# A change to a kernel

A Trainium2 kernel in raw Bass. Each change is traced through the code before it is run; then its result is given, and at the end why.

## The inputs

From the reference program:

~~~python
D_MODEL = 1024
BATCH = 1
SEQ = 256
DEPTH = 1
NSA_HEADS = 8
NSA_KV_HEADS = 2
NSA_GROUP = NSA_HEADS // NSA_KV_HEADS
NSA_HEAD_DIM = 128
CMP_BLOCK = 32
CMP_STRIDE = 16
CMP_HIDDEN = 256
SEL_BLOCK = 64
SEL_TOPK = 16
WINDOW = 512
NSA_Q_BLOCK = 64
MLA_HEADS = 8
MLA_Q_RANK = 384
MLA_KV_RANK = 256
MLA_NOPE_DIM = 128
MLA_ROPE_DIM = 64
MLA_QK_DIM = MLA_NOPE_DIM + MLA_ROPE_DIM
MLA_V_DIM = 128
MLA_Q_BLOCK = 128
D_FF = 2816
CONV_WIDTH = 3
ROPE_THETA = 10000.0
NORM_EPS = 1e-6
NEG_INF = -1e30
SEL_FORCE = 1e9
W_NSA_Q = NSA_HEADS * NSA_HEAD_DIM
W_NSA_KV = NSA_KV_HEADS * NSA_HEAD_DIM
IN_SPLITS = (W_NSA_Q,
             W_NSA_KV, W_NSA_KV,
             W_NSA_KV, W_NSA_KV,
             W_NSA_KV, W_NSA_KV,
             3 * NSA_HEADS,
             MLA_Q_RANK, MLA_KV_RANK,
             MLA_ROPE_DIM,
             2 * D_MODEL)
IN_WIDTH = sum(IN_SPLITS)
IN_OFFSETS = tuple(int(v) for v in np.cumsum(IN_SPLITS)[:-1])
DEPTH_2 = 2
N_ODD = DEPTH_2 // 2
def setup_inputs(seed=0):
    out = dict(first_inputs(seed))
    for name, value in second_inputs(seed + 1).items():
        if name != "x":
            out[name + "_2"] = value
    return out
def setup_inputs(seed=0):
    import zlib
    import numpy as np
    out = dict(_drawn_inputs(seed))
    spreads = {}
    factors = {'attn_norm': 7.677,
     'nsa_q_norm': 8.0,
     'nsa_kc_norm': 8.0,
     'nsa_ks_norm': 8.0,
     'nsa_kw_norm': 8.0,
     'cmp_k_pe': 3.802,
     'mla_cq_norm': 8.0,
     'mla_ckv_norm': 8.0,
     'mla_q_norm': 8.0,
     'mla_k_norm': 8.0,
     'b_conv': 39.477,
     'b_pw1_2': 52.765,
     'ln_b_2': 121.58,
     'b_pw2_2': 71.248,
     'ffn_norm': 8.0,
     'cmp_v_pe': 2.955,
     'norm_mix_pre_2': 11.499,
     'norm_mix_post_2': 27.969,
     'norm_ffn_pre_2': 13.598,
     'norm_ffn_post_2': 27.461,
     'b_dw_2': 34.159,
     'ln_g_2': 40.904,
     'b_forget_2': 8.0}
    for name, (base, spread) in spreads.items():
        noise = np.random.default_rng([zlib.crc32(name.encode()), seed]).standard_normal(out[name].shape)
        drawn = base * np.exp(spread * noise) if base else spread * noise
        out[name] = __import__('jax').numpy.asarray(drawn.astype(out[name].dtype))
    for name, factor in factors.items():
        out[name] = (out[name] * factor).astype(out[name].dtype)
    return out
~~~

## The kernel

This version passes the check below. Parts that the changes do not touch are left out, as marked.

~~~python
import numpy as np
import concourse.bass as bass
from concourse import mybir
F32 = mybir.dt.float32
F32R = mybir.dt.float32r
ACT = mybir.ActivationFunctionType
ALU = mybir.AluOpType
AX = mybir.AxisListType.X
D, S = 1024, 256
NF = 22
NEG = -1e30
EPS = 1e-6
def _param_table():
    names = [("attn_norm", 8), ("ffn_norm", 8), ("b_ada", 48), ("c", 8), ("nsa_q_norm", 1), ("nsa_kc_norm", 1),
             ("nsa_ks_norm", 1), ("nsa_kw_norm", 1), ("q_sw", 1), ("ks_sw", 1), ("kw_sw", 1),
# ... lines 16 to 22 stand in the diff
        out[n] = (at, k)
        at += k
    return out, at
PT_, NPAR = _param_table()
CT_ = {}
NCON = 0
for _n, _k in [("ident", 128), ("ones_lo", 128), ("ones_hi", 128), ("perm64", 128), ("perm32", 128),
               ("cos", 256), ("sin", 256), ("cosr", 256), ("sinr", 256), ("mask2", 256), ("tri", 256),
# ... lines 31 to 36 stand in the diff
    "uq": [(3, 512)] * 3, "ukv": [(2, 1024)] * 2, "wo": [(8, 256)] * 4,
    "up": [(8, 256)] * 22, "down": [(8, 256), (8, 256), (6, 256)] * 4,
    "win2": [(8, 256)] * 12, "wf2": [(8, 8)], "wout2": [(8, 256)] * 4,
    "f0": [(8, 256)] * 22, "g0": [(8, 256), (8, 256), (6, 256)] * 4,
    "pw1": [(8, 256)] * 8, "pw2": [(8, 256)] * 4,
# ... lines 42 to 85 left out
    def hit(self, *key):
        self.n += self.step
        assert self.value.setdefault(key, self.n) == self.n, key
        return self.sem
class Count:
    def _op(self, *a, **k):
# ... lines 92 to 98 stand in the diff
    def take(self, reader):
        self.i = (self.i + 1) % len(self.bufs)
        old, self.free[self.i] = self.free[self.i], reader
        return self.bufs[self.i], old
# ... lines 103 to 108 left out
def build(nc, ins, out):
    place = [-(-nc.sbuf_base // 64) * 64]
    def sb(name, shape, dt=F32):
        n = 4
        for k in shape[1:]:
            n *= k
        at, place[0] = place[0], place[0] + -(-n // 32) * 32
        return nc.alloc_sbuf_tensor_at(name, shape, dt, offset=at)
    def pair(name, nch):
        return sb(name + "_h", [128, nch, 256], F32R), sb(name + "_l", [128, nch, 256], F32R)
    par, con = sb("par_sb", [128, NPAR]), sb("con_sb", [128, NCON])
    X = sb("X", [128, 8, 256])
    ones, epst = sb("ones", [128, 128]), sb("epst", [128, 8])
# ... lines 122 to 124 left out
    H = pair("H", 8)
    sqt = [sb(f"sq{i}", [128, 512]) for i in range(2)]
    rst = [sb(f"rst{i}", [128, 512]) for i in range(2)]
    tm = [sb(f"tm{i}", [128, 512]) for i in range(4)]
# ... lines 129 to 136 left out
    place[0] = phase
# ... lines 138 to 147 left out
    place[0] = late
# ... lines 149 to 153 left out
    place[0] = attn
# ... lines 155 to 159 left out
    place[0] = attn
# ... lines 161 to 163 left out
            [sb(f"soft{i}", [128, 8]) for i in range(3)])
    ptc = [rst[1][:, 0:256], rst[1][:, 256:512]]
    place[0] = phase
    Mt = sb("Mt", [128, 8, 256])
# ... lines 168 to 173 stand in the diff
    fv = sb("fv", [128, 2, 8, 128])
    lf, lt1, lt2 = sb("lf", [128, 2, 8]), sb("lt1", [128, 2, 8]), sb("lt2", [128, 2, 8])
    ctok = sb("ctok", [128, 2, 8])
    nlb = [sb(f"nlb{i}", [128, 2, 128]) for i in range(2)]
    soft_f = ([sb(f"P{i}", [128, 384])[:] for i in range(3)], [sb(f"PT{i}", [128, 384])[:] for i in range(2)],
              [sb(f"smf{i}", [128, 8]) for i in range(3)])
# ... lines 180 to 191 stand in the diff
    def sig(name, step=1):
        s = Sig(nc.alloc_semaphore(name), step)
        sigs.append(s)
        return s
    par_in, x_in, con_in, cw2_in = (sig(n, 16) for n in ("par_in", "x_in", "con_in", "cw2_in"))
    raw_in = [sig(f"raw_in{r}", 16) for r in range(NR)]
    stored = sig("stored", 16)
    w_hi, w_lo, unit = sig("w_hi"), sig("w_lo"), sig("unit")
    const_set, c_exp, c_silu = sig("const_set"), sig("c_exp"), sig("c_silu")
    ada_sum, ada_row, ada_col, mod_set = sig("ada_sum"), sig("ada_row"), sig("ada_col"), sig("mod_set")
    sq_set, stat, rs_ln, rs = sig("sq_set"), sig("stat"), sig("rs_ln"), sig("rs")
    n_mul, n_hi, n_lo = sig("n_mul"), sig("n_hi"), sig("n_lo")
    zeroed, tab_set = sig("zeroed"), sig("tab_set")
# ... lines 205 to 211 left out
    m_sq, m_stat, m_nope, m_rope = sig("m_sq"), sig("m_stat"), sig("m_nope"), sig("m_rope")
    gt_exp, gt_set = sig("gt_exp"), sig("gt_set")
    cmp_sc, cmp_max, cmp_p, cmp_w = sig("cmp_sc"), sig("cmp_max"), sig("cmp_p"), sig("cmp_w")
    score, smax, sneg, sexp, snorm = sig("score"), sig("smax"), sig("sneg"), sig("sexp"), sig("snorm")
    turned, t_copy, pv, o_set = sig("turned"), sig("t_copy"), sig("pv"), sig("o_set")
    x_dve, x_pool, mt_mul = sig("x_dve"), sig("x_pool"), sig("mt_mul")
    u_id, u_conv, u_silu, u_mul, u_rn = sig("u_id"), sig("u_conv"), sig("u_silu"), sig("u_mul"), sig("u_rn")
# ... lines 219 to 227 stand in the diff
    def cc(name, a=0, b=None):
        o, k = CT_[name]
        return con[:, o + a:o + (k if b is None else b)]
    def v2(t):
        return t.rearrange("p (k t) -> p k t", t=256)
    def bc2(t, n=2):
        return t.unsqueeze(1).to_broadcast([128, n, 256])
# ... lines 235 to 245 left out
    def parts(key):
        _, nk, w = off[key]
        return nk, w, ((0, (nk + 1) // 2 * w), ((nk + 1) // 2 * w, nk * w))
    def split_hi(act, key):
        j = SAT[key]
        for half, (a, b) in enumerate(parts(key)[2]):
# ... lines 252 to 255 left out
            act.activation(whi[j % NS][:, a:b], raw_of(key)[:, a:b], ACT.Copy).then_inc(w_hi.hit(key, half), 1)
    def split_lo(dve, key):
        j = SAT[key]
        for half, (a, b) in enumerate(parts(key)[2]):
            dve.wait_ge(*w_hi(key, half))
            dve.tensor_tensor(wlo[j % NS][:, a:b], raw_of(key)[:, a:b], whi[j % NS][:, a:b].bitcast(F32),
                              ALU.subtract).then_inc(w_lo.hit(key, half), 1)
# ... lines 263 to 271 left out
    G, M = Ring(banks[0:3]), Ring(banks[3:7])
    where = Places(banks[0])
    bank7 = [()]
    def mm_fm(pe, key, act, ready, bank, col, k0=0, start=True, stop=True, by_k=False, done=None, k_range=None,
              m_range=(0, 1)):
        nk, w, _ = parts(key)
# ... lines 278 to 283 left out
        for n, (m, kt) in enumerate(steps):
# ... lines 285 to 290 left out
            for i, (a, b) in enumerate(PR):
                ins_ = pe.matmul(bank[:, m * 256:(m + 1) * 256], wt[a][:, kt * w + col + m * 128:kt * w + col + m * 128 + 128],
                                 act[b][:, k0 + kt, :], start=kt == 0 and i == 0 and start and (m == 0 or not fold),
                                 stop=kt == nk - 1 and i == 2 and stop, skip_group_check=fold)
            if n == len(steps) - 1 and done:
                ins_.then_inc(done, 1)
    def mm_tm(pe, key, act, ready, bank, col, width, done):
        nk, w, _ = parts(key)
        j = SAT[key]
        wt = (whi[j % NS], wlo[j % NS])
        for t in range(2):
            for kt in range(nk):
# ... lines 303 to 306 left out
                for i, (a, b) in enumerate(PR):
                    ins_ = pe.matmul(bank[:, t * width:(t + 1) * width], act[b][:, kt, t * 128:(t + 1) * 128],
                                     wt[a][:, kt * w + col:kt * w + col + width], start=kt == 0 and i == 0,
                                     stop=kt == nk - 1 and i == 2)
        ins_.then_inc(done, 1)
# ... lines 312 to 315 left out
    sq_ring, zt_ring, rst_ring, tm_ring = Ring(sqt), Ring(zts), Ring(rst), Ring(tm)
    def square(act, src, st, p, ready, n=512, bias=None):
        buf, old = sq_ring.take(stat(st, p))
        if old:
            act.wait_ge(*old)
        if ready:
            act.wait_ge(*ready)
        where["sq", st, p] = buf
        act.activation(buf[:, 0:n], src, ACT.Square).then_inc(sq_set.hit(st, p), 1)
    def stat_pe(pe, st, p, src, n, first, last, ready, reader=None):
        pe.wait_ge(*ready)
        if first and bank7[0]:
            pe.wait_ge(*bank7[0])
        for j in range(n):
            ins_ = pe.matmul(banks[7][:, 0:256], ones[:], src[:, j * 256:(j + 1) * 256], start=first and j == 0,
                             stop=last and j == n - 1)
        ins_.then_inc(stat.hit(st, p), 1)
        if last:
            bank7[0] = reader or rs_ln(st)
    def rstd(act, st, ready, dim, src, to, n=256, eps=0, free=()):
        act.wait_ge(*ready)
        if free:
            act.wait_ge(*free)
        act.activation(to[:, 0:n], src, ACT.Ln, bias=epst[:, eps:eps + 1], scale=1.0 / dim).then_inc(rs_ln.hit(st), 1)
        act.wait_ge(*rs_ln(st))
        act.activation(to[:, 0:n], to[:, 0:n], ACT.Exp, scale=-0.5).then_inc(rs.hit(st), 1)
    def temp(dve, key, reader):
        buf, old = tm_ring.take(reader)
        if old:
            dve.wait_ge(*old)
        where[key] = buf
        return buf
# ... lines 348 to 351 left out
    def norm_hi(act, gen, k, to, add=None, used=()):
# ... lines 353 to 360 left out
    def norm_lo(dve, gen, k, to, add=None):
        dve.wait_ge(*n_hi(gen, k))
        x = where["tm", gen, k]
        if add is None:
            dve.tensor_tensor(to[1][:, k, :], x[:, 0:256], to[0][:, k, :].bitcast(F32),
                              ALU.subtract).then_inc(n_lo.hit(gen, k), 1)
        else:
            dve.scalar_tensor_tensor(out=to[1][:, k, :], in0=x[:, 0:256], scalar=add,
                                     in1=to[0][:, k, :].bitcast(F32), op0=ALU.add,
                                     op1=ALU.subtract).then_inc(n_lo.hit(gen, k), 1)
    def ada_mm_pe(pe, u):
        b, old = G.take(ada_row(u))
# ... lines 373 to 379 left out
        for kt in range(8):
            ins_ = pe.matmul(b[0:1, 0:256], cs[:, kt:kt + 1], r[:, kt * 256:kt * 256 + 256], start=kt == 0, stop=kt == 7)
        ins_.then_inc(unit.hit("ada", u), 1)
    def ada_row_act(act, u):
# ... lines 384 to 386 left out
        act.activation(rows[u % 4][0:1, :], where["ada", u][0:1, 0:256], ACT.Copy).then_inc(ada_row.hit(u), 1)
# ... lines 388 to 390 left out
        b, old = G.take(mod_set(u))
# ... lines 392 to 413 left out
    def ada_sums_pe(pe, u):
        b, old = G.take(mod_set(u))
# ... lines 416 to 420 left out
        for m in range(2):
            for j in range(2):
                ins_ = pe.matmul(b[:, m:m + 1], x[:, j * 256 + m * 128:j * 256 + m * 128 + 128], ones[:, 0:1], start=j == 0,
                                 stop=j == 1)
        ins_.then_inc(ada_col.hit(u), 1)
# ... lines 426 to 439 left out
        b, old = G.take(z_copy("kc"))
# ... lines 441 to 451 left out
    def head_act(act):
        act.preload_act_table_set("natural_log_exp_and_others")
        act.wait_ge(*par_in())
        act.activation(ce[:], pc("c", 0, 8), ACT.Exp, scale=-1.0).then_inc(c_exp.hit(), 1)
# ... lines 456 to 469 left out
    def tail_dve(dve, j):
# ... lines 471 to 473 left out
        dve.scalar_tensor_tensor(out=gmod[:, 2 * j:2 * j + 2], in0=mod[:, 8 + 2 * j:10 + 2 * j], scalar=1.0,
                                 in1=pc("attn_norm", 2 * j, 2), op0=ALU.add, op1=ALU.mult).then_inc(n_mul.hit("g", j), 1)
        if j == 0:
            dve.wait_ge(*rs("x0"))
        dve.wait_ge(*n_mul("g", j))
        for k in (2 * j, 2 * j + 1):
            norm_mul(dve, "A", k, X, gmod[:, k:k + 1], rst[0])
        for k in (2 * j, 2 * j + 1):
            norm_lo(dve, "A", k, H, add=mod[:, k:k + 1])
# ... lines 483 to 488 stand in the diff
        dve.tensor_scalar(ce[:], ce[:], 1.0, None, ALU.add).then_inc(c_silu.hit(0), 1)
        dve.wait_ge(*c_silu(0))
        dve.reciprocal(ce[:], ce[:]).then_inc(c_silu.hit(1), 1)
        dve.wait_ge(*c_silu(1))
        dve.tensor_tensor(cs[:], pc("c", 0, 8), ce[:], ALU.mult).then_inc(c_silu.hit(2), 1)
# ... lines 494 to 506 left out
    def head_copy_act(act, name, key):
        b = where[key]
        buf, old = zt_ring.take(rope_set(name))
# ... lines 510 to 513 left out
        act.activation(buf[:], b[:], ACT.Copy).then_inc(z_copy.hit(name), 1)
# ... lines 515 to 520 left out
    def head_pe2(pe, name):
        pm, old = M.take(rope_b(name))
# ... lines 523 to 526 left out
        pe.matmul(pm[:], cc("perm64"), where["z", name][:], start=True, stop=True).then_inc(perm_done.hit(name), 1)
# ... lines 528 to 535 left out
        buf, old = rst_ring.take(rope_set(name))
        where["r", name] = buf
        rstd(act, name, ones_done(name), 128, where["sm", name][:], buf, n=512, free=old)
    def rope_dve(dve, name, z, zs, C, S_, dst, n, r=None):
        a, b = (v2(temp(dve, ("rope", i, name), rope_set(name))[:])[:, 0:n, :] for i in range(2))
        dve.tensor_tensor(a, z, bc2(C, n), ALU.mult).then_inc(rope_a.hit(name), 1)
        dve.wait_ge(*perm_done(name))
        dve.tensor_tensor(b, zs, bc2(S_, n), ALU.mult).then_inc(rope_b.hit(name), 1)
# ... lines 544 to 546 left out
        else:
            dve.tensor_tensor(a, a, b, ALU.add).then_inc(rope_ab.hit(name), 1)
            dve.wait_ge(*rope_ab(name))
            dve.wait_ge(*rs(name))
            dve.tensor_tensor(dst, a, r, ALU.mult).then_inc(rope_set.hit(name), 1)
    def head_dve2(dve, name):
        dve.wait_ge(*z_copy(name))
        if name == "kc":
            dve.wait_ge(*con_in())
            C, S_ = cc("cos"), cc("sin")
        else:
            t = tabs["q" if name[0] == "q" else name]
            dve.wait_ge(*tab_set("q" if name[0] == "q" else name))
            C, S_ = t[0][:], t[1][:]
        rope_dve(dve, name, v2(where["z", name][:]), v2(where["pm", name][:]), C, S_, DST[name], 2,
                 None if name == "kc" else v2(where["r", name][:]))
    def cmp_pe(pe, nm, ui):
# ... lines 564 to 567 left out
        key = (nm + "1", ui)
        pe.wait_ge(*raw_ready(key))
        for j in range(8):
            jj = ui * 8 + j
            ins_ = pe.matmul(banks[7][0:30, 0:256], xb[kv][:, jj, :], raw_of(key)[:, j * 256:j * 256 + 256], start=jj == 0,
                             stop=jj == 31)
        ins_.then_inc(unit.hit(*key), 1)
        if ui == 3:
            bank7[0] = cmp_row(kv)
    def cmp_row_act(act, kv):
        act.wait_ge(*unit(("ck1", "cv1")[kv], 3))
        act.activation(hrow[kv][:], banks[7][0:30, 0:256], ACT.Copy).then_inc(cmp_row.hit(kv), 1)
    def hidden_pe(pe, kv):
        b, old = M.take(cmp_hid(kv, 2))
# ... lines 582 to 586 left out
        pe.transpose(b[:, 32:62], hrow[kv][:, 128:256], cc("ident")[0:30, 0:30]).then_inc(cmp_turn.hit(kv), 1)
    def hid_z(kv):
        return where["hid", kv][:, 0:64].rearrange("p (m n) -> p m n", n=32)[:, :, 0:30]
    def hidden_act(act, kv):
        act.wait_ge(*cmp_turn(kv))
        act.activation(hid[2 * kv + 1][:], hid_z(kv), ACT.Exp, scale=-1.0).then_inc(cmp_exp.hit(kv), 1)
# ... lines 593 to 601 left out
        b, old = G.take(cmp_set("k"))
# ... lines 603 to 610 left out
        buf, old = sq_ring.take(ones_done("kcmp"))
# ... lines 612 to 617 left out
        sm, old = M.take(rs_ln("kcmp"))
# ... lines 619 to 624 left out
        buf, old = rst_ring.take(cmp_set("k"))
# ... lines 626 to 629 left out
        dve.scalar_tensor_tensor(out=kcn[:], in0=where["key"][:, 0:30], scalar=pc("nsa_kc_norm"),
                                 in1=where["r", "kcmp"][:, 0:30], op0=ALU.mult, op1=ALU.mult).then_inc(cmp_set.hit("k"), 1)
    def value_pe(pe):
        b, old = G.take(cmp_set("v"))
# ... lines 634 to 637 left out
        for g in range(2):
            for m in range(2):
                ins_ = pe.matmul(b[0:15, g * 128:(g + 1) * 128], hid[2][:, m, g * 15:(g + 1) * 15],
# ... lines 641 to 647 left out
    def gemm_pe(pe, key, act, ready, reader, by_k=False):
        b, old = G.take(reader)
        if old:
            pe.wait_ge(*old)
        where[key] = b
        mm_fm(pe, key, act, ready, b, 0, by_k=by_k, done=unit.hit(*key))
# ... lines 654 to 708 left out
    def windows_pool(pool, kv, pe_):
        for g in range(2):
            for jj in range(2):
# ... lines 712 to 714 left out
                ins_ = pool.tensor_tensor(dst, src, pb, ALU.add)
# ... lines 716 to 732 left out
        for n, key, k0, m in (("vs", ("win", 8), 0, 3), ("vw", ("win", 9), 3, 2)):
# ... lines 734 to 740 left out
        b, old = G.take(gt_exp())
# ... lines 742 to 745 left out
        pm, old = M.take(rope_b("kr"))
# ... lines 747 to 758 left out
        for half in range(4):
# ... lines 760 to 773 left out
        for half in range(4):
# ... lines 775 to 781 left out
    def mla_stat_pe(pe, n, p, rsq, ones2):
        sm, old = M.take(rs_ln(n, p))
# ... lines 784 to 787 left out
        sq = where["msq", n, p]
        for j in range(2):
            pe.matmul(sm[:, j * 256:j * 256 + 256], ones[:], sq[:, j * 256:j * 256 + 256], start=True, stop=False)
            ins_ = pe.matmul(sm[:, j * 256:j * 256 + 256], cc(ones2[j]), rsq, start=False, stop=True)
        ins_.then_inc(m_stat.hit(n, p), 1)
    def mla_sq_act(act, n, p, nope):
        buf, old = sq_ring.take(m_stat(n, p))
# ... lines 795 to 799 left out
        buf, old = rst_ring.take(m_rope(n, p))
        where["r", n, p] = buf
        key = (n, p)
# ... lines 803 to 808 left out
    def latent_act(act):
# ... lines 810 to 813 left out
        for n, key, dst, lat, k0, m in (("vs", ("win", 8), vs, cqn, 0, 3), ("vw", ("win", 9), vw, ckvn, 3, 2)):
# ... lines 815 to 826 left out
        act.activation(gtmp[:], where["wg", 0][:, 0:48].rearrange("p (t g) -> p t g", g=24), ACT.Exp,
                       scale=-1.0).then_inc(gt_exp.hit(), 1)
# ... lines 829 to 837 left out
        for half in range(4):
# ... lines 839 to 851 left out
        for half in range(4):
# ... lines 853 to 862 left out
        for n, key, lat, k0, m, gn in (("vs", ("win", 8), cqn, 0, 3, "mla_cq_norm"),
                                       ("vw", ("win", 9), ckvn, 3, 2, "mla_ckv_norm")):
# ... lines 865 to 885 left out
        for half in range(4):
# ... lines 887 to 890 left out
        for half in range(4):
# ... lines 892 to 897 left out
        key = ("mq", p)
# ... lines 899 to 932 left out
        def __init__(self, name, lhs, rhs, vals, scale, gate=None, mask=None, start=True, stop=True, cmp=None, done=None):
# ... lines 934 to 1114 left out
        free = list(M.free)
# ... lines 1116 to 1187 left out
        dve.tensor_scalar(mod[:, 16:24], mod[:, 16:24], 0.5, None, ALU.mult).then_inc(mod_set.hit("half"), 1)
# ... lines 1189 to 1193 left out
        b, old = G.take(reader)
        if old:
            pe.wait_ge(*old)
        where[name, c] = b
# ... lines 1198 to 1228 left out
        buf, old = rst_ring.take(n_mul(gen, 7))
# ... lines 1230 to 1244 left out
    def up_act(act):
        act.wait_ge(*mod_set(19))
        norm8_act(act, "F", "wo", adds=lambda k: mod[:, 24 + k:25 + k], used=unit("wo", 3))
        for c in range(NF):
# ... lines 1249 to 1255 left out
            for m in range(2):
                act.activation(w[:, m, :], z[:, m, :], ACT.Identity, bias=pc("b_conv", 2 * c + m),
                               scale=pc("w_conv", (2 * c + m) * 3 + 2)).then_inc(u_id.hit(c, m), 1)
# ... lines 1259 to 1276 left out
        dve.tensor_tensor(gl[1][:, c, :], where["tm", n, c][:, 0:256], gl[0][:, c, :].bitcast(F32), ALU.subtract).then_inc(
            g_lo.hit(n, c), 1)
# ... lines 1279 to 1339 left out
    def project_act(act, name, nk3=False, bias=None, free=()):
        act.preload_act_table_set("natural_log_exp_and_others")
        for c in range(4):
            last = (name, 3 * c + 2) if nk3 else (name, c)
# ... lines 1344 to 1375 left out
        buf, old = rst_ring.take(mt_mul(name, 7))
# ... lines 1377 to 1446 left out
        key = ("win2", i)
# ... lines 1448 to 1455 left out
    def fox_act(act, i):
        key = ("win2", i)
# ... lines 1458 to 1468 left out
        else:
            if i == 8:
                act.wait_ge(*zeroed("fk"))
            for m in range(2):
                for e in range(2):
                    rw = slice(64 * e, 64 * e + 64)
                    ins_ = act.activation(fk[rw, 2 * (k + m) + e, :], b[rw, m * 256:(m + 1) * 256], ACT.Copy)
            ins_.then_inc(ev_act.hit("fk", i - 8), 1)
    def fox_dve(dve, i):
        key = ("win2", i)
# ... lines 1479 to 1486 left out
        else:
# ... lines 1488 to 1490 left out
            for e in range(2):
                src = z.rearrange("p t (a e d) -> p t a e d", e=2, d=64)[:, :, :, e, :]
                dst = fv[:, :, h0:h0 + 4, :].rearrange("p t (a e) d -> p t a e d", e=2)[:, :, :, e, 64 * e:64 * e + 64]
                for t in range(2):
                    ins_ = dve.tensor_copy(dst[:, t], src[:, t])
# ... lines 1496 to 1499 left out
        dve.tensor_scalar(x, gct[:, kk, :], pc("short", kk * 3 + 2), None, ALU.mult).then_inc(f_conv.hit(kk, 0), 1)
        for s in (1, 2):
            dve.wait_ge(*f_conv(kk, s - 1))
            dve.scalar_tensor_tensor(out=x[:, s:256], in0=gct[:, kk, 0:256 - s], scalar=pc("short", kk * 3 + 2 - s),
                                     in1=x[:, s:256], op0=ALU.mult, op1=ALU.add).then_inc(f_conv.hit(kk, s), 1)
# ... lines 1505 to 1522 left out
    def mask_pe(pe, h):
        if not 0 <= h < 8:
            return
        b, old = G.take(f_mask(h))
# ... lines 1527 to 1532 left out
        pe.matmul(b[:, 128:256], n2[:, 1, :], cc("tri", 0, 128), start=False, stop=True, skip_group_check=True).then_inc(
            f_cum.hit(h), 1)
    def mix0_pe(pe):
        for i in range(6, 12):
            fox_pe(pe, i)
        b, old = G.take(f_lf(0))
# ... lines 1539 to 1543 left out
        b, old = M.take(f_one("ct"))
# ... lines 1545 to 1550 left out
        pe.matmul(b[:, 8:16], cc("tri", 0, 128), lf[:, 1, :], start=False, stop=True).then_inc(f_cum.hit("ct"), 1)
# ... lines 1552 to 1556 left out
        free = list(M.free)
# ... lines 1558 to 1560 left out
    def mix0_act(act):
# ... lines 1562 to 1568 left out
        act.activation(lt2[:], lt2[:], ACT.Exp, scale=-1.0).then_inc(f_one.hit("exp"), 1)
        act.wait_ge(*f_lf(1))
        act.activation(lt2[:], lt2[:], ACT.Ln).then_inc(f_one.hit("ln"), 1)
        fox_act(act, 0)
        act.wait_ge(*f_cum("ct"))
        act.activation(ctok[:], where["ct"][:, 0:16].rearrange("p (t h) -> p t h", t=2), ACT.Copy).then_inc(f_one.hit("ct"), 1)
        def done(j):
# ... lines 1576 to 1580 left out
            act.activation(buf[:, 0:256], OB[:, 0:256], ACT.Copy).then_inc(ev_act.hit("fox", p), 1)
            where["yx", p] = buf
            act.wait_ge(*ev_act("fox", p))
            act.activation(yc[0][:, 4 + p, :], buf[:, 0:256], ACT.Copy).then_inc(n_hi.hit("Y", 4 + p), 1)
# ... lines 1585 to 1591 left out
    def mix0_dve(dve):
# ... lines 1593 to 1602 left out
        dve.wait_ge(*f_one("ln"))
        dve.scalar_tensor_tensor(out=lf[:], in0=lt1[:], scalar=0.0, in1=lt2[:], op0=ALU.min, op1=ALU.subtract).then_inc(
# ... lines 1605 to 1610 left out
        def done(j):
            p = j.done[1]
            dve.wait_ge(*n_hi("Y", 4 + p))
            dve.tensor_tensor(yc[1][:, 4 + p, :], where["yx", p][:, 0:256], yc[0][:, 4 + p, :].bitcast(F32),
                              ALU.subtract).then_inc(n_lo.hit("Y", 4 + p), 1)
# ... lines 1616 to 1619 left out
                short_dve(dve, SHORT_AT.index(n))
        jobs_dve(dve, FOX, soft_f, fill, lambda h: mask_dve(dve, h), done)
        project_dve(dve, "wout2")
    def mix0_pool(pool):
# ... lines 1624 to 1657 stand in the diff
            if old:
                act.wait_ge(*old)
# ... lines 1660 to 1749 stand in the diff
        latent_pe(pe)
        attn_pe(pe)
        wo_pe(pe)
# ... lines 1753 to 1780 left out
        buf, old = rst_ring.take(mt_mul("g1", 7))
# ... lines 1782 to 1815 left out
    def sp_program(sp):
        sp.dma_start(par[:], ins["par"]).then_inc(par_in.hit(), 16)
        for i, key in enumerate(ORDER):
            if i == 2:
                sp.dma_start(X[:].rearrange("p k t -> p (k t)"), ins["x"]).then_inc(x_in.hit(), 16)
            if i == 12:
                sp.dma_start(con[:], ins["con"]).then_inc(con_in.hit(), 16)
            if i == 14:
# ... lines 1824 to 1829 stand in the diff
            src = ins[key[0]][o:o + 128 * nk * w].rearrange("(p f) -> p f", p=128)
            sp.dma_start(raw[i % NR][:, 0:nk * w], src).then_inc(raw_in[i % NR].hit(i // NR), 16)
        for k in range(8):
            sp.wait_ge(*x_new("g1", k, None))
            sp.dma_start(out[:, k * 256:(k + 1) * 256], X[:, k, :]).then_inc(stored.hit(k), 16)
        sp.wait_ge(*stored(7))
# ... lines 1836 to 1856 left out
def _consts():
    f = np.float32
    c = np.zeros((128, NCON), f)
    def put(n, a):
        o, k = CT_[n]
        c[:, o:o + k] = a
    p = np.arange(128)
    put("ident", np.eye(128))
    put("ones_lo", (p < 64).astype(f)[:, None] * np.ones((1, 128), f))
    put("ones_hi", (p >= 64).astype(f)[:, None] * np.ones((1, 128), f))
    for n, h in (("perm64", 64), ("perm32", 32)):
        m = np.zeros((128, 128), f)
        m[p ^ h, p] = 1.0
        put(n, m)
    pos = np.arange(S, dtype=f)
    for cn, sn, dim in (("cos", "sin", 128), ("cosr", "sinr", 64)):
        half = dim // 2
        inv = (f(10000.0) ** (-np.arange(half, dtype=f) * f(2.0) / f(dim))).astype(f)
        ang = (pos[:, None] * inv[None, :]).astype(f)
        co, si = np.cos(ang).T, np.sin(ang).T
        idx = p % half
        sign = np.where(p % dim < half, -1.0, 1.0).astype(f)[:, None]
        put(cn, co[idx])
        put(sn, si[idx] * sign)
    q = p[:, None]
    k = p[None, :]
    put("mask2", np.concatenate([np.zeros((128, 128)), np.where(k <= q, 0.0, NEG)], 1))
    put("tri", np.concatenate([(q <= k).astype(f), np.ones((128, 128))], 1))
    n = np.arange(15)
    ok = np.stack([(16 * n[None, :] + 31) <= (p[:, None] + 128 * t) for t in range(2)], 1).reshape(128, 30)
# ... lines 1887 to 1892 stand in the diff
    r = range
    par = np.zeros((128, NPAR), np.float32)
    def put(n, a):
        o, k = PT_[n]
        par[:, o:o + k] = a
# ... lines 1898 to 1905 left out
    for a, s in (("mq", "mla_q_norm"), ("mk", "mla_k_norm")):
# ... lines 1907 to 1910 left out
        put(a + "_rsw", np.concatenate([sw, sw])[:, None])
    pair = [x for c in r(22) for x in (c, 22 + c)]
    put("w_conv", i["w_conv"][0].reshape(3, 44, 128)[:, pair].transpose(2, 1, 0).reshape(128, 132))
    put("b_conv", i["b_conv"][0].reshape(44, 128)[pair].T)
    for n, s in (("mix_pre", "norm_mix_pre_2"), ("mix_post", "norm_mix_post_2"), ("ffn_pre", "norm_ffn_pre_2"),
                 ("ffn_post", "norm_ffn_post_2")):
        put(n, _cols(i[s]))
# ... lines 1918 to 1928 stand in the diff
    def blocks(a, n, w=256):
        return [np.arange(a + w * j, a + w * (j + 1)) for j in r(n)]
    o = _OFFS
    win = i["w_in"][0]
    cq = np.concatenate([np.arange(o[8], o[11]), np.arange(o[10], o[11])])
    cols = (blocks(o[1], 1) + blocks(o[2], 1) + blocks(o[0], 4) + blocks(o[3], 1) + blocks(o[5], 1) + blocks(o[4], 1)
# ... lines 1935 to 1962 left out
def kernel(**inputs):
# ... lines 1964 to 1967 left out
    ins = {n: nc.dram_tensor(n, a.shape, F32, kind="ExternalInput").ap() for n, a in arrays.items()}
# ... lines 1969 to 1973 left out
~~~

## The check

Each version is built for the chip and then run in the instruction-level simulator with its race detector on. The run must end, and the outputs must be finite and agree with the reference within bounds. A version can fail by a data race, a semaphore race, a deadlock, NaN or inf, wrong values, a read of memory that it has not written, or a refusal by the build. The simulator fills memory that was never written with NaN and refuses most reads of bytes that still belong to an earlier tile.

## Change 1, to the kernel above

~~~diff
--- before.py
+++ after.py
@@ -16,7 +16,7 @@
              ("cmp_k_pe", 32), ("cmp_v_pe", 32), ("mla_cq_norm", 3), ("mla_ckv_norm", 2),
              ("mq_nope", 1), ("mk_nope", 1), ("mq_rope", 1), ("mk_rope", 1), ("mq_rsw", 1), ("mk_rsw", 1),
              ("w_conv", 132), ("b_conv", 44), ("mix_pre", 16), ("mix_post", 16), ("ffn_pre", 16), ("ffn_post", 16),
-             ("short", 12), ("b_pw1", 16), ("w_dw", 248), ("b_dw", 8), ("ln_g", 8), ("ln_b", 8), ("b_pw2", 8),
+             ("short", 12), ("b_pw1", 16), ("ln_g", 8), ("ln_b", 8), ("b_pw2", 8),
              ("b_forget", 8)]
     at, out = 0, {}
     for n, k in names:
@@ -31,6 +31,7 @@
                ("cadd", 30), ("cmul", 30)]:
     CT_[_n] = (NCON, _k)
     NCON += _k
+NDFT = 1920
 UNITS = {
     "win": [(8, 256)] * 21, "wg": [(8, 24)], "ada": [(8, 256)] * 24,
     "ck1": [(8, 256)] * 4, "ck2": [(2, 128)], "cv1": [(8, 256)] * 4, "cv2": [(2, 128)],
@@ -92,7 +93,7 @@
         return self
     preload_act_table_set = matmul = transpose = activation = mul = tensor_tensor = tensor_scalar = scalar_tensor_tensor = _op
     tensor_copy = tensor_reduce = tensor_tensor_reduce = reciprocal = memset = dma_start = _op
-    wait_ge = then_inc = _op
+    bn_stats = bn_aggr = wait_ge = then_inc = _op
 class Ring:
     def __init__(self, bufs):
         self.bufs, self.i, self.free = bufs, -1, [()] * len(bufs)
@@ -168,6 +169,7 @@
     block2 = place[0]
     gl = pair("gl", NF)
     uw = [sb(f"uw{i}", [128, 2, 256]) for i in range(3)]
+    ffn_end = place[0]
     place[0] = block2
     gbt, gct = sb("gbt", [128, 4, 256]), sb("gct", [128, 4, 256])
     fq, fk = sb("fq", [128, 4, 256]), sb("fk", [128, 8, 256])
@@ -180,12 +182,16 @@
     mh = [sb(f"mh{i}", [128, 384]) for i in range(3)]
     yc = pair("yc", 8)
     place[0] = block2
-    U = sb("U", [128, 8, 286])
-    Cv = sb("Cv", [128, 8, 256])
-    mu = sb("mu", [128, 256])
-    NPE, NACT = 10, 7
-    pt = [[sb(f"pt{i}_{k}", [128, 256]) for k in range(NACT)] for i in range(2)]
-    dg = [[sb(f"dg{i}_{k}", [128, 128]) for k in range(NPE)] for i in range(2)]
+    Wr, Wi, Wn, Wc = (sb(n, [128, 1024]) for n in ("Wr", "Wi", "Wn", "Wc"))
+    Yc = sb("Yc", [128, 1024])
+    Cv = sb("Cv", [128, 2, 1024])
+    ut = [sb(f"ut{i}", [128, 2, 256]) for i in range(2)]
+    Ya = [sb(f"Ya{i}", [128, 2, 256]) for i in range(2)]
+    Yb = sb("Yb", [128, 2, 256])
+    bst, lnp = sb("bst", [128, 2, 4, 6]), sb("lnp", [128, 2, 4])
+    place[0] = max(place[0], ffn_end)
+    dft = sb("dft", [128, NDFT])
+    wdw = sb("wdw", [31, 1024])
     banks = [nc.alloc_psum_tensor(f"ps{i}", [128, 512], F32) for i in range(8)]
     SB, TB, OB = banks[3:5], banks[5:7], banks[7]
     sigs = []
@@ -219,9 +225,10 @@
     g_hi, g_lo = sig("g_hi"), sig("g_lo")
     f_gate, f_conv, f_mask = sig("f_gate"), sig("f_conv"), sig("f_mask")
     f_neg, f_cum, f_lf, f_one = sig("f_neg"), sig("f_cum"), sig("f_lf"), sig("f_one")
-    glu, dg_set, tap_act, tap_pool, tap_pe, tap_dve = (sig(n) for n in ("glu", "dg_set", "tap_act", "tap_pool", "tap_pe",
-                                                                       "tap_dve"))
-    conv_sum, conv_set, ln_mu, ln_c, ln_silu = sig("conv_sum"), sig("conv_set"), sig("ln_mu"), sig("ln_c"), sig("ln_silu")
+    glu, u_turn, u_copy, dft_w, dft_ws, dft_u = (sig(n) for n in ("glu", "u_turn", "u_copy", "dft_w", "dft_ws", "dft_u"))
+    dft_p, dft_y, dft_done, cv_set, bn_set = (sig(n) for n in ("dft_p", "dft_y", "dft_done", "cv_set", "bn_set"))
+    ln_var, ln_rstd, ln_x, ln_turn, ln_silu = (sig(n) for n in ("ln_var", "ln_rstd", "ln_x", "ln_turn", "ln_silu"))
+    dft_in, bdw_in = sig("dft_in", 16), sig("bdw_in", 16)
     def pc(name, i=0, n=1):
         a = PT_[name][0]
         return par[:, a + i:a + i + n]
@@ -483,6 +490,7 @@
     def head_dve(dve):
         dve.memset(ones[:], 1.0).then_inc(const_set.hit("ones"), 1)
         dve.memset(epst[:, 0:1], EPS).then_inc(const_set.hit("eps0"), 1)
+        dve.memset(epst[:, 2:4], -0.5)
         dve.memset(epst[:, 1:2], 1e-5).then_inc(const_set.hit("eps1"), 1)
         dve.wait_ge(*par_in())
         dve.wait_ge(*c_exp())
@@ -1624,34 +1632,135 @@
         pool.wait_ge(*n_mul("mix0", 0))
         pool.memset(fk[:], 0.0).then_inc(zeroed.hit("fk"), 1)
         pool.memset(fv[:], 0.0).then_inc(zeroed.hit("fv"), 1)
-    K0 = NPE + NACT
-    def taps_pe(pe, c):
-        b, old = M.take(conv_set(c))
-        if old:
-            pe.wait_ge(*old)
-        where["tap", c] = b
-        pe.wait_ge(*dg_set(c))
+    FD = dft[:, 0:768].rearrange("p (t m) -> p t m", t=2)
+    FW = dft[0:31, 768:1152]
+    GI = dft[:, 1152:1920].rearrange("p (m t) -> p m t", m=3)
+    def taps_pe(pe, m, half):
+        b, old = M.take(dft_ws(m, half))
+        if old:
+            pe.wait_ge(*old)
+        where["taps", m, half] = b
+        pe.matmul(b[:], FW[:, m * 128:(m + 1) * 128], wdw[:, half * 512:(half + 1) * 512], start=True, stop=True).then_inc(
+            dft_w.hit(m, half), 1)
+    def taps_act(act, m, half):
+        b, cols = where["taps", m, half], slice(half * 512, half * 512 + 512)
+        act.wait_ge(*dft_w(m, half))
+        if m == 1:
+            act.mul(Wn[:, cols], b[:], -1.0)
+        act.activation((Wr, Wi, Wc)[m][:, cols], b[:], ACT.Copy).then_inc(dft_ws.hit(m, half), 1)
+    def glu_turn_pe(pe, c):
+        if c % 2 == 0:
+            b, old = M.take(u_copy(c // 2))
+            if old:
+                pe.wait_ge(*old)
+            where["ut", c // 2] = b
+        b, x = where["ut", c // 2], where["tm", "glu", c]
         pe.wait_ge(*glu(c))
-        for k in range(NPE):
-            ins_ = pe.matmul(b[:, 0:256], dg[c % 2][k][:], U[:, c, k:k + 256], start=k == 0, stop=k == NPE - 1)
-        ins_.then_inc(tap_pe.hit(c), 1)
+        for t in range(2):
+            ins_ = pe.transpose(b[:, t * 256 + c % 2 * 128:t * 256 + c % 2 * 128 + 128], x[:, t * 128:(t + 1) * 128], cc("ident"))
+        ins_.then_inc(u_turn.hit(c), 1)
+    def turned_act(act, p):
+        act.wait_ge(*u_turn(2 * p + 1))
+        if p >= 2:
+            act.wait_ge(*dft_u(p - 2))
+        act.activation(ut[p % 2][:], v2(where["ut", p][:]), ACT.Copy).then_inc(u_copy.hit(p), 1)
+    def forward_pe(pe, p):
+        a, old = M.take(dft_p(p, "c"))
+        if old:
+            pe.wait_ge(*old)
+        c, old = M.take(dft_p(p, "c"))
+        if old:
+            pe.wait_ge(*old)
+        where["A", p], where["C", p] = a, c
+        pe.wait_ge(*u_copy(p))
+        for m in range(3):
+            o = (a[:, 0:256], a[:, 256:512], c[:, 0:256])[m]
+            for t in range(2):
+                ins_ = pe.matmul(o, FD[:, t, m * 128:(m + 1) * 128], ut[p % 2][:, t, :], start=t == 0, stop=t == 1)
+        ins_.then_inc(dft_u.hit(p), 1)
+    def product_dve(dve, p):
+        a, y, cols = v2(where["A", p][:]), Ya[p % 2], slice(p * 256, p * 256 + 256)
+        dve.wait_ge(*dft_u(p))
+        if p == 0:
+            dve.wait_ge(*dft_ws(2, 1))
+        if p >= 2:
+            dve.wait_ge(*dft_done(p - 2))
+        if p >= 1:
+            dve.wait_ge(*dft_y(p - 1))
+        dve.tensor_tensor(Yb[:, 0, :], a[:, 1, :], Wn[:, cols], ALU.mult)
+        dve.tensor_tensor(Yb[:, 1, :], a[:, 0, :], Wi[:, cols], ALU.mult)
+        dve.tensor_tensor(y[:], a, bc2(Wr[:, cols]), ALU.mult).then_inc(dft_p.hit(p, "a"), 1)
+        if p == 0:
+            dve.wait_ge(*bdw_in())
+        dve.tensor_tensor(Yc[0:58, cols], where["C", p][0:58, 0:256], Wc[0:58, cols], ALU.mult).then_inc(dft_p.hit(p, "c"), 1)
+        dve.wait_ge(*dft_p(p, "a"))
+        dve.tensor_tensor(y[:], y[:], Yb[:], ALU.add).then_inc(dft_y.hit(p), 1)
+    def inverse_pe(pe, p):
+        b, old = M.take(cv_set(p))
+        if old:
+            pe.wait_ge(*old)
+        where["cv", p] = b
+        pe.wait_ge(*dft_y(p))
+        ys = (Ya[p % 2][:, 0, :], Ya[p % 2][:, 1, :], Yc[:, p * 256:p * 256 + 256])
+        for t in range(2):
+            for m in range(3):
+                ins_ = pe.matmul(b[:, t * 256:(t + 1) * 256], GI[:, m, t * 128:(t + 1) * 128], ys[m], start=m == 0, stop=m == 2)
+        ins_.then_inc(dft_done.hit(p), 1)
+    def conv_act(act, p):
+        act.wait_ge(*dft_done(p))
+        act.activation(Cv[:, :, p * 256:(p + 1) * 256], v2(where["cv", p][:]), ACT.Copy).then_inc(cv_set.hit(p), 1)
+    def stats_dve(dve, p):
+        dve.wait_ge(*cv_set(p))
+        for t in range(2):
+            ins_ = dve.bn_stats(bst[:, t, p, :], Cv[:, t, p * 256:(p + 1) * 256])
+        ins_.then_inc(bn_set.hit(p), 1)
+    def ln_turn_pe(pe, p):
+        b, old = M.take(ln_silu(2 * p + 1))
+        if old:
+            pe.wait_ge(*old)
+        where["lnT", p] = b
+        pe.wait_ge(*ln_x(p // 2, 1))
+        pe.wait_ge(*ln_x(p // 2, 0))
+        for m in range(2):
+            for t in range(2):
+                ins_ = pe.transpose(b[:, m * 256 + t * 128:m * 256 + t * 128 + 128],
+                                    Cv[:, t, p * 256 + m * 128:p * 256 + m * 128 + 128], cc("ident"))
+        ins_.then_inc(ln_turn.hit(p), 1)
     def mix1_pe(pe):
+        pe.wait_ge(*dft_in(1))
+        for m, half in ((0, 0), (0, 1), (1, 0), (1, 1)):
+            taps_pe(pe, m, half)
         for c in range(8):
             gemm_pe(pe, ("pw1", c), H, normed("mix1") if c == 0 else held, glu(c), by_k=c == 0)
-            if c:
-                taps_pe(pe, c - 1)
-            if c > 1:
-                stat_pe(pe, "mu", c - 2, Cv[:, c - 2, :], 1, c == 2, False, conv_set(c - 2))
-        taps_pe(pe, 7)
-        for c in (6, 7):
-            stat_pe(pe, "mu", c, Cv[:, c, :], 1, False, c == 7, conv_set(c), reader=ln_mu())
+            if c == 0:
+                taps_pe(pe, 2, 0)
+                taps_pe(pe, 2, 1)
+            else:
+                glu_turn_pe(pe, c - 1)
+            if c in (3, 5, 7):
+                forward_pe(pe, (c - 3) // 2)
+            if c in (4, 6):
+                inverse_pe(pe, (c - 4) // 2)
+        glu_turn_pe(pe, 7)
+        inverse_pe(pe, 2)
+        forward_pe(pe, 3)
+        inverse_pe(pe, 3)
         for p in range(4):
-            stat_pe(pe, "lnv", p, where["sq", "lnv", p], 2, p == 0, p == 3, sq_set("lnv", p))
+            ln_turn_pe(pe, p)
         project_pe(pe, "pw2", H, normed("ln"))
     def mix1_act(act):
         norm8_act(act, "mix1", "mix1", used=unit("f0", 21))
+        for m, half in ((0, 0), (0, 1), (1, 0), (1, 1)):
+            taps_act(act, m, half)
         for c in range(8):
             next_hi(act, ("pw1", c))
+            if c == 1:
+                taps_act(act, 2, 0)
+                taps_act(act, 2, 1)
+            if c in (3, 5, 7):
+                turned_act(act, (c - 3) // 2)
+            if c in (5, 7):
+                conv_act(act, (c - 5) // 2)
             buf, old = zt_ring.take(glu(c))
             b = where["pw1", c]
             act.wait_ge(*unit("pw1", c))
@@ -1660,90 +1769,68 @@
             where["sig", c] = buf
             act.activation(buf[:, 0:256], b[:, 256:512], ACT.Sigmoid, bias=pc("b_pw1", 2 * c + 1)).then_inc(
                 ev_act.hit("sig", c), 1)
-            if c > 1:
-                act.wait_ge(*tap_pe(c - 2))
-            for k in range(NPE):
-                ins_ = act.activation(dg[c % 2][k][:], cc("ident"), ACT.Copy, scale=pc("w_dw", c * 31 + k))
-            ins_.then_inc(dg_set.hit(c), 1)
-            act.wait_ge(*glu(c))
-            if c > 1:
-                act.wait_ge(*conv_sum(c - 2))
-            for k in range(NACT):
-                act.activation(pt[c % 2][k][:], U[:, c, NPE + k:NPE + k + 256], ACT.Copy,
-                               scale=pc("w_dw", c * 31 + NPE + k)).then_inc(tap_act.hit(c, k), 1)
-        act.preload_act_table_set("natural_log_exp_and_others")
-        act.wait_ge(*stat("mu", 7))
-        act.mul(mu[:], banks[7][:, 0:256], 1.0 / D).then_inc(ln_mu.hit(), 1)
-        for p in range(4):
-            square(act, Cv[:, 2 * p:2 * p + 2, :], "lnv", p, ln_c(2 * p + 1))
-        buf, old = rst_ring.take(n_mul("ln", 7))
-        where["r", "ln"] = buf
-        rstd(act, "lnv", stat("lnv", 3), D, banks[7][:, 0:256], buf, eps=1, free=old)
+        turned_act(act, 3)
+        act.activation(lnp[:, :, 3], epst[:, 0:2], ACT.Silu)
+        conv_act(act, 2)
+        conv_act(act, 3)
+        act.wait_ge(*ln_var("t1"))
+        for half in range(2):
+            x = Cv[:, 1, half * 512:(half + 1) * 512]
+            act.activation(x, x, ACT.Identity, bias=lnp[:, 1, 1:2], scale=lnp[:, 1, 0:1]).then_inc(ln_x.hit(half, 1), 1)
         for k in range(8):
             x = where["tm", "ln", k][:, 0:256]
-            act.wait_ge(*n_mul("ln", k))
-            act.activation(x, x, ACT.Silu, bias=pc("ln_b", k)).then_inc(ln_silu.hit(k), 1)
-            act.wait_ge(*ln_silu(k))
+            act.wait_ge(*ln_turn(k // 2))
+            if k >= 4:
+                act.wait_ge(*n_lo("ln", k - 4))
+            act.activation(x, where["lnT", k // 2][:, k % 2 * 256:k % 2 * 256 + 256], ACT.Silu, bias=pc("ln_b", k),
+                           scale=pc("ln_g", k)).then_inc(ln_silu.hit(k), 1)
             if k == 0:
                 act.wait_ge(*unit("pw1", 7))
-            act.activation(H[0][:, k, :], x, ACT.Copy).then_inc(n_hi.hit("ln", k), 1)
+            if k % 2:
+                act.wait_ge(*ln_silu(k))
+                act.activation(H[0][:, k, :], x, ACT.Copy).then_inc(n_hi.hit("ln", k), 1)
         project_act(act, "pw2", bias=lambda k: pc("b_pw2", k), free=(x_dve("g0", 6), x_pool("g0", 7)))
     def mix1_dve(dve):
         norm8_dve(dve, "mix1", "mix1", lambda k: pc("mix_pre", 8 + k))
-        def end(c):
-            cv = Cv[:, c, :]
-            dve.wait_ge(*tap_dve(c, "sum"))
-            dve.wait_ge(*tap_pool(c, NACT - 1))
-            dve.tensor_tensor(cv, cv, pt[c % 2][0][:], ALU.add).then_inc(conv_sum.hit(c), 1)
-            dve.wait_ge(*conv_sum(c))
-            dve.wait_ge(*tap_pe(c))
-            dve.tensor_tensor(cv, cv, where["tap", c][:, 0:256], ALU.add).then_inc(conv_set.hit(c), 1)
         for c in range(8):
             next_lo(dve, ("pw1", c))
-            if c == 0:
-                dve.wait_ge(*zeroed("U"))
+            if c in (4, 6):
+                product_dve(dve, (c - 4) // 2)
+            if c in (5, 7):
+                stats_dve(dve, (c - 5) // 2)
+            x = temp(dve, ("tm", "glu", c), u_turn(c))
             dve.wait_ge(*ev_act("sig", c))
-            dve.scalar_tensor_tensor(out=U[:, c, 30:286], in0=where["pw1", c][:, 0:256], scalar=pc("b_pw1", 2 * c),
+            dve.scalar_tensor_tensor(out=x[:, 0:256], in0=where["pw1", c][:, 0:256], scalar=pc("b_pw1", 2 * c),
                                      in1=where["sig", c][:, 0:256], op0=ALU.add, op1=ALU.mult).then_inc(glu.hit(c), 1)
-            cv, y = Cv[:, c, :], temp(dve, ("tm", "conv", c), tap_dve(c, "sum"))[:, 0:256]
-            dve.wait_ge(*glu(c))
-            dve.tensor_scalar(cv, U[:, c, K0:K0 + 256], pc("w_dw", c * 31 + K0), pc("b_dw", c), ALU.mult, ALU.add).then_inc(
-                tap_dve.hit(c, K0), 1)
-            dve.tensor_scalar(y, U[:, c, K0 + 1:K0 + 257], pc("w_dw", c * 31 + K0 + 1), None, ALU.mult).then_inc(
-                tap_dve.hit(c, K0 + 1), 1)
-            for k in range(K0 + 2, 31):
-                o = cv if (k - K0) % 2 == 0 else y
-                dve.wait_ge(*tap_dve(c, k - 2))
-                dve.scalar_tensor_tensor(out=o, in0=U[:, c, k:k + 256], scalar=pc("w_dw", c * 31 + k), in1=o, op0=ALU.mult,
-                                         op1=ALU.add).then_inc(tap_dve.hit(c, k), 1)
-            dve.wait_ge(*tap_dve(c, 30))
-            dve.tensor_tensor(cv, cv, y, ALU.add).then_inc(tap_dve.hit(c, "sum"), 1)
-            if c:
-                end(c - 1)
-        end(7)
-        dve.wait_ge(*ln_mu())
+        product_dve(dve, 2)
+        stats_dve(dve, 2)
+        product_dve(dve, 3)
+        stats_dve(dve, 3)
+        dve.wait_ge(*bn_set(3))
+        for t in range(2):
+            ins_ = dve.bn_aggr(lnp[:, t, 1:3], bst[:, t, :, :])
+        ins_.then_inc(ln_var.hit("aggr"), 1)
+        dve.wait_ge(*ln_var("aggr"))
+        dve.tensor_scalar(lnp[:, :, 2], lnp[:, :, 2], 1e-5, None, ALU.add).then_inc(ln_var.hit("eps"), 1)
+        dve.wait_ge(*ln_rstd())
+        dve.scalar_tensor_tensor(out=lnp[:, :, 1], in0=lnp[:, :, 1], scalar=-1.0, in1=lnp[:, :, 0], op0=ALU.mult,
+                                 op1=ALU.mult).then_inc(ln_var.hit("t1"), 1)
+        dve.wait_ge(*ln_var("t1"))
+        for half in range(2):
+            x = Cv[:, 0, half * 512:(half + 1) * 512]
+            dve.tensor_scalar(x, x, lnp[:, 0, 0:1], lnp[:, 0, 1:2], ALU.mult, ALU.add).then_inc(ln_x.hit(half, 0), 1)
         for k in range(8):
-            dve.tensor_tensor(Cv[:, k, :], Cv[:, k, :], mu[:], ALU.subtract).then_inc(ln_c.hit(k), 1)
-        dve.wait_ge(*rs("lnv"))
-        for k in range(8):
-            dve.wait_ge(*ln_c(k))
             x = temp(dve, ("tm", "ln", k), n_lo("ln", k))
-            dve.scalar_tensor_tensor(out=x[:, 0:256], in0=Cv[:, k, :], scalar=pc("ln_g", k),
-                                     in1=where["r", "ln"][:, 0:256], op0=ALU.mult, op1=ALU.mult).then_inc(n_mul.hit("ln", k), 1)
-            if k:
-                norm_lo(dve, "ln", k - 1, H)
-        norm_lo(dve, "ln", 7, H)
+            dve.wait_ge(*ln_silu(k))
+            if k % 2 == 0:
+                dve.tensor_copy(H[0][:, k, :], x[:, 0:256]).then_inc(n_hi.hit("ln", k), 1)
+            norm_lo(dve, "ln", k, H)
         project_dve(dve, "pw2")
     def mix1_pool(pool):
         pool.wait_ge(*unit("g0", 11))
-        pool.memset(U[:], 0.0).then_inc(zeroed.hit("U"), 1)
-        for c in range(8):
-            acc = pt[c % 2][0][:]
-            for k in range(1, NACT):
-                pool.wait_ge(*tap_act(c, k))
-                if k > 1:
-                    pool.wait_ge(*tap_pool(c, k - 1))
-                pool.tensor_tensor(acc, acc, pt[c % 2][k][:], ALU.add).then_inc(tap_pool.hit(c, k), 1)
+        pool.memset(Yc[:], 0.0).then_inc(zeroed.hit("Yc"), 1)
+        pool.wait_ge(*ln_var("eps"))
+        pool.tensor_tensor(lnp[:, :, 0], lnp[:, :, 2], epst[:, 2:4], ALU.pow).then_inc(ln_rstd.hit(), 1)
     def pe_program(pe):
         head_pe(pe)
         proj_pe(pe)
@@ -1824,6 +1911,13 @@
                 sp.wait_ge(*n_lo("A", 7))
                 for k, n in enumerate(("ck2", "cv2")):
                     sp.dma_start(cw2[k][:], ins[n].rearrange("(p f) -> p f", p=128)).then_inc(cw2_in.hit(k), 16)
+            if key == ("f0", 3):
+                sp.wait_ge(*unit("wout2", 3))
+                sp.dma_start(dft[:], ins["dft"]).then_inc(dft_in.hit(0), 16)
+                sp.dma_start(wdw[:], ins["wdw"]).then_inc(dft_in.hit(1), 16)
+            if key == ("pw1", 6):
+                sp.wait_ge(*zeroed("Yc"))
+                sp.dma_start(Yc[58:59, :], ins["bdw"]).then_inc(bdw_in.hit(), 16)
             o, nk, w = off[key]
             if i >= NR:
                 sp.wait_ge(*freed(ORDER[i - NR]))
@@ -1887,6 +1981,33 @@
     put("cadd", np.where(ok, 0.0, NEG))
     put("cmul", ok)
     return c
+def _transforms():
+    n, t, k = 286, np.arange(256), np.arange(31)
+    f, e = np.arange(1, 129), np.arange(129, 143)
+    w = 2 * np.pi / n
+    def re(f, x):
+        return np.cos(w * (np.outer(x, f) % n))
+    def im(f, x):
+        return -np.sin(w * (np.outer(x, f) % n))
+    def last(x, kinds):
+        out = np.zeros((len(x), 128))
+        for j, kind in enumerate(kinds):
+            out[:, 14 * j:14 * j + 14] = kind(e, x)
+        out[:, 56:58] = re(np.array([0, 143]), x)
+        return out
+    out = np.zeros((128, NDFT))
+    fwd = np.concatenate([re(f, t), im(f, t), last(t, (re, im, re, im))], 1)
+    out[:, 0:768] = fwd.reshape(2, 128, 384).transpose(1, 0, 2).reshape(128, 768)
+    lag = 30 - k
+    out[0:31, 768:1152] = np.concatenate([re(f, lag), im(f, lag), last(lag, (re, im, im, re))], 1)
+    inv = np.zeros((128, 3, 256))
+    inv[:, 0], inv[:, 1] = 2 / n * re(f, t).T, 2 / n * im(f, t).T
+    for j, g in enumerate((re(e, t), -re(e, t), im(e, t), im(e, t))):
+        inv[14 * j:14 * j + 14, 2] = 2 / n * g.T
+    inv[56:58, 2] = re(np.array([0, 143]), t).T / n
+    inv[58, 2] = 1.0
+    out[:, 1152:1920] = inv.reshape(128, 768)
+    return out.astype(np.float32)
 _OFFS = np.cumsum([0, 1024, 256, 256, 256, 256, 256, 256, 24, 384, 256, 64, 2048])
 def _layout(inp):
     i = {k: np.asarray(v) for k, v in inp.items()}
@@ -1918,11 +2039,11 @@
     put("short", i["w_short_conv_2"][0].reshape(3, 4, 128).transpose(2, 1, 0).reshape(128, 12))
     pair8 = [x for c in r(8) for x in (c, 8 + c)]
     put("b_pw1", i["b_pw1_2"][0].reshape(16, 128)[pair8].T)
-    put("w_dw", i["w_dw_2"][0].reshape(31, 8, 128).transpose(2, 1, 0).reshape(128, 248))
-    for n, s in (("b_dw", "b_dw_2"), ("ln_g", "ln_g_2"), ("ln_b", "ln_b_2"), ("b_pw2", "b_pw2_2")):
+    for n, s in (("ln_g", "ln_g_2"), ("ln_b", "ln_b_2"), ("b_pw2", "b_pw2_2")):
         put(n, _cols(i[s][0]))
     put("b_forget", np.broadcast_to(i["b_forget_2"][0][None, :], (128, 8)))
-    out = {"par": par, "con": _consts(),
+    out = {"par": par, "con": _consts(), "dft": _transforms(), "wdw": np.ascontiguousarray(i["w_dw_2"][0]),
+           "bdw": i["b_dw_2"],
            "x": np.ascontiguousarray(i["x"][0].T.reshape(8, 128, 256).transpose(1, 0, 2).reshape(128, 2048))}
     k8 = [(0, 8)]
     k22 = [(0, 8), (8, 16), (16, 22)]
~~~

### Trace

1. The diff, hunk by hunk.
   - `par` loses `w_dw` and `b_dw`; `NDFT = 1920` is added; `Count` learns `bn_stats` and `bn_aggr`.
   - `ffn_end` is saved. U, mu, pt and dg go. Wr, Wi, Wn, Wc, Yc, Cv, ut, Ya, Yb, bst and lnp start at `block2`; dft and wdw sit past `ffn_end`.
   - New Sigs include `ln_x`, `ln_var`, `ln_rstd`, `dft_in` and `bdw_in`.
   - `epst[:, 2:4]` gets -0.5.
   - The convolution becomes forward transform, product and inverse on the M banks 3..6. Statistics use `bn_stats`, the inverse root runs on Pool, and normalised data is turned back by PE.
   - In the LN tail, `n_hi("ln", k)` is hit by DVE for even k and ACT for odd k.
   - SP adds three DMAs, for dft, wdw and row 58 of Yc. `_transforms` and `_layout` supply them.

2. Does the new layout overwrite live FFN data? `gl` is 2*22*1024 = 45056 bytes and `uw` 6144, so `ffn_end` is `block2` + 51200. Wr..Wc take 16384 bytes, Yc reaches 20480, Cv 28672, ut 32768, Ya 36864, Yb 38912, bst 39104, lnp 39136. All of it lies under `gl`. PE reads `gl` in g0. ACT writes Wr only after `dft_w`, from PE matmuls behind g0; Pool clears Yc after `unit("g0", 11)`. Closed. The SBUF total cannot be formed, because the base is in omitted lines.

3. Does the dft DMA land on live data? It starts 51200 bytes past `block2` and may cover part of `yc`. SP waits `unit("wout2", 3)`, the projection that reads yc last. PE waits `dft_in(1)`, value 32, the sum of both 16s, so no partial count satisfies it. Both loads have landed by then.

4. Who writes Yc before PE reads all 128 rows? Pool clears it and hits `zeroed("Yc")`. SP waits on that and loads row 58. DVE at p = 0 waits `bdw_in` before writing rows 0..57. PE waits `dft_y(p)`. Rows 59..127 are zero. The chain covers every row.

5. Product loop. At p = 0, Yb gets both cross terms, y gets the direct product with `dft_p(0, "a")`, and the add waits for that. At p = 1 the wait `dft_y(0)` protects Yb. At p = 3, `dft_done(1)` protects Ya[1]. A and C banks are released by `dft_p(p, "c")`, after DVE's later bank read. The spectral algebra is (ar*Wr + ai*Wn, ai*Wr + ar*Wi) with Wn = -Wi, a complex product. Fine.

6. ACT/PE exchange. `turned_act` for p = 2 waits `dft_u(0)` before rewriting ut[0]. PE's turns wait `glu(c)`, and the temp slot is reclaimed on `u_turn(c)`. At c = 4 DVE needs `dft_u(0)`, issued by PE at c = 3. No cycle appears there.

7. LN parameters. `bn_aggr` puts mean in column 1 and variance in 2; eps is added; Pool waits `ln_var("eps")` and writes column 0. The -0.5 memset precedes it on DVE by a long chain. DVE waits `ln_rstd()`, forms -mean*rstd and hits `ln_var("t1")`, which ACT awaits. Closed. The Trainium skill does not say whether Pool has a pow.

8. Who increments `ln_x`? ACT: `.then_inc(ln_x.hit(half, 1), 1)` for half 0, 1. DVE: `.then_inc(ln_x.hit(half, 0), 1)` for half 0, 1. `Sig.hit` does `self.n += self.step` and returns the one `self.sem`. Thus one semaphore takes four increments from two engines. Both start from `ln_var("t1")`, and nothing orders one engine's increments against the other's; the Trainium skill's architecture overview says the engines run in parallel and synchronise only through semaphores.

9. Which values result? If ACT's program is traced first, (0,1) = 1, (1,1) = 2, (0,0) = 3, (1,0) = 4. PE waits `ln_x(0, 1)`, value 1, then `ln_x(0, 0)`, value 3. The first wait means ACT's half 0, but DVE's first increment meets it as well. The value 3 is reached by ACT 2 + DVE 1 or by ACT 1 + DVE 2. The data happens to be safe: any three of the four include both half-0 writes. Yet the wait is still met by different increments on different schedules. With the programs traced in the other order the same holds, the roles exchanged.

10. Is this sharing repeated in `n_hi`? DVE: `dve.tensor_copy(H[0][:, k, :], ...).then_inc(n_hi.hit("ln", k), 1)` for 0, 2, 4, 6. ACT does 1, 3, 5, 7. The earlier printed hits of `n_hi` are on ACT. With ACT traced first, all its hits take lower numbers, so `n_hi("ln", 0)` is at least four above the value before the LN hits.

11. Run it with a base of B hits before LN. ACT's odd hits give B+1..B+4, and `n_hi("ln", 0)` is B+5 or more. DVE at k = 0 adds one and calls `norm_lo`, which waits for B+5 or more. ACT can supply k = 1 and k = 3, then at k = 4 waits `n_lo("ln", 0)`. The semaphore stands at B+3. DVE waits on ACT and ACT on DVE, so this place stalls as well. The order in which programs are traced is in omitted lines; with DVE first, the early ACT values would be shifted by 4 instead.

12. Which is met first? In the ACT-first order, the `ln_x` waits in `ln_turn_pe` come before any `ln_silu`, hence before the `n_hi` waits. The two unordered increment streams on `ln_x` arise on every schedule. The stall of step 11 follows later.

13. Forecast: memory ordering, layout and algebra hold where printed. Two semaphores are each fed by two engines with one running count. `ln_x` is reached first and is a wait that different increments can meet, so a semaphore race is the likelier report; a hang at `n_hi("ln", 0)` is the rival, should the shared semaphore itself go unreported.

Verdict before the run: it fails with a semaphore race (chance of passing: 6 in 100).

### Result

The version failed with a semaphore race.

~~~text
SemaphoreRace: PE (I-7661) waits for semaphore $197 ln_x >= 1, which can be met by DVE (I-13852) (incremented it to 1) and also by Activation (I-11256) (incremented it to 3), Activation (I-11257) (incremented it to 4): on hardware the wait may pass after either.
~~~

## Trying a fix

Steps 8 and 9 found this: in the message PE's `ln_x >= 1` is met by DVE's increment to 1 or Activation's to 3 or 4. Each engine needs its own count. Step 10's `n_hi` has the same slip, so all its hits return to ACT.

~~~diff
--- before.py
+++ after.py
@@ -229,4 +229,5 @@
     dft_p, dft_y, dft_done, cv_set, bn_set = (sig(n) for n in ("dft_p", "dft_y", "dft_done", "cv_set", "bn_set"))
     ln_var, ln_rstd, ln_x, ln_turn, ln_silu = (sig(n) for n in ("ln_var", "ln_rstd", "ln_x", "ln_turn", "ln_silu"))
+    ln_xa = sig("ln_xa")
     dft_in, bdw_in = sig("dft_in", 16), sig("bdw_in", 16)
     def pc(name, i=0, n=1):
@@ -1720,5 +1721,5 @@
             pe.wait_ge(*old)
         where["lnT", p] = b
-        pe.wait_ge(*ln_x(p // 2, 1))
+        pe.wait_ge(*ln_xa(p // 2))
         pe.wait_ge(*ln_x(p // 2, 0))
         for m in range(2):
@@ -1777,5 +1778,5 @@
         for half in range(2):
             x = Cv[:, 1, half * 512:(half + 1) * 512]
-            act.activation(x, x, ACT.Identity, bias=lnp[:, 1, 1:2], scale=lnp[:, 1, 0:1]).then_inc(ln_x.hit(half, 1), 1)
+            act.activation(x, x, ACT.Identity, bias=lnp[:, 1, 1:2], scale=lnp[:, 1, 0:1]).then_inc(ln_xa.hit(half), 1)
         for k in range(8):
             x = where["tm", "ln", k][:, 0:256]
@@ -1787,7 +1788,6 @@
             if k == 0:
                 act.wait_ge(*unit("pw1", 7))
-            if k % 2:
-                act.wait_ge(*ln_silu(k))
-                act.activation(H[0][:, k, :], x, ACT.Copy).then_inc(n_hi.hit("ln", k), 1)
+            act.wait_ge(*ln_silu(k))
+            act.activation(H[0][:, k, :], x, ACT.Copy).then_inc(n_hi.hit("ln", k), 1)
         project_act(act, "pw2", bias=lambda k: pc("b_pw2", k), free=(x_dve("g0", 6), x_pool("g0", 7)))
     def mix1_dve(dve):
@@ -1823,6 +1823,4 @@
             x = temp(dve, ("tm", "ln", k), n_lo("ln", k))
             dve.wait_ge(*ln_silu(k))
-            if k % 2 == 0:
-                dve.tensor_copy(H[0][:, k, :], x[:, 0:256]).then_inc(n_hi.hit("ln", k), 1)
             norm_lo(dve, "ln", k, H)
         project_dve(dve, "pw2")
~~~

`ln_xa` counts only ACT and `ln_x` only DVE, so both PE waits name fixed increments. ACT makes every `n_hi` hit in order; DVE's `norm_lo` waits for it, and ACT's reuse wait on `n_lo("ln", k - 4)` looks back four steps, so no cycle forms. One more semaphore is taken, with `ln_x` at $197 of 256. What remains is a later fault that the stopped run hid, such as values or left-out waits. Chance of passing: 85 in 100.

The patched version passed the check.

The run confirms that the patched version passes in the simulator; it was not run on a chip. The patch cures the mixed count on `ln_x`. The try's "Each engine needs its own count" is stricter than the rule: a wait that orders one engine's increments after the other's would also do. For `ln_x` the split only quiets the check, because the old waits already covered the data. The `n_hi` hunks are the part that can change whether the program ends. It gives up DVE's share of the `H[0]` copies, and no run tested that hunk alone. The forecast's "ACT makes every `n_hi` hit" is shown only for printed lines.

## Why change 1 failed

The message shows the deciding rule: an increment that a wait did not count, but that can meet it in place of a counted one, is a race when it is ordered neither after the wait nor after the increments that the wait counted. With DVE's increment to 1 counted, DVE's second one follows it in order, but nothing orders Activation's two, and those are the ones that the message lists. `Sig.hit` gives each hit a number from one running count, and a wait for that number, unless it is the sum of all the increments, names that hit only if the increments arrive in the order of the numbers. Before the change, the hits of `n_hi("ln", k)` were all on ACT, and those of `ln_c` and `conv_set` all on DVE.

The code settles harm from the `ln_x` waits: with two increments per engine, `>= 3` includes both half-0 writes and `>= 4` all writes, so PE's transposes get finished data on a chip. There the checker alone objects. The mix on `n_hi` is different: numbered ACT-first it would stall, though no run showed that.

The trace in hindsight. The forecast was right, and step 8 decided it. Step 9's count holds: a wait for value 1 can be met by an increment of either engine; its finding that the data stays safe also recounts. Steps 10 and 11 named a second fault, in `n_hi`. The patched version lacks it, since ACT again makes all eight `n_hi("ln", k)` hits. The stall was not run and rested on the left-out tracing order. Step 7's doubt about `ALU.pow` on Pool is settled for build and simulator only, since the patched version keeps that line and passed.

To carry over. When a change splits a loop's work between two engines, take each wait on a semaphore that both engines now increment, and check that every increment it does not count is ordered after the wait or after the increments that it does count. A wait for the sum of all the increments leaves none uncounted. Check also that the running count numbers the hits in the order in which they arrive, wherever a wait names one of them. Then test separately whether the data and the progress survive any interleaving.
